# A change to a kernel

A Trainium2 kernel in raw Bass. Each change is traced through the code before it is run; then its result is given, and at the end why.

## The inputs

From the reference program:

~~~python
D_MODEL = 2048
BATCH = 1
SEQ = 256
DEPTH = 1
GRID_W = 64
CTX_LEN = 256
EPS = 1e-6
POOL_GROUPS = 4
POOL_WINDOWS = (2, 4, 8, 16)
POOL_W = D_MODEL // 2
POOL_GC = POOL_W // POOL_GROUPS
POOL_OUT = D_MODEL // POOL_GROUPS
FOUR_GROUPS = 4
FOUR_W = D_MODEL // 2
FOUR_GC = FOUR_W // FOUR_GROUPS
D_SSD = D_MODEL
HEAD_DIM = 64
SSD_HEADS = D_SSD // HEAD_DIM
SSD_GROUPS = 4
HEADS_PER_GROUP = SSD_HEADS // SSD_GROUPS
D_STATE = 128
CONV_W = 5
CHUNK = 128
D_FF = ((8 * D_MODEL // 3 + 255) // 256) * 256
XBC = D_SSD + 2 * SSD_GROUPS * D_STATE
SSD_IN = XBC + 2 * SSD_HEADS
Z_OFF = SSD_IN
POOL_OFF = Z_OFF + D_SSD
FOUR_OFF = POOL_OFF + POOL_W
GATE_OFF = FOUR_OFF + FOUR_W
N_IN = GATE_OFF + 3 * D_MODEL
HG_HEADS = 8
HG_DK = 128
HG_DV = 128
HG_WIDTH = HG_HEADS * HG_DV
HG_CHUNK = 32
ATT_HEADS = 8
ATT_KV_HEADS = 2
HEAD_DIM_2 = 128
ATT_WIDTH = ATT_HEADS * HEAD_DIM_2
WINDOW = 128
ATT_BLOCK = 128
ROPE_THETA = 10000.0
D_MIX = HG_WIDTH + ATT_WIDTH
N_MOD = 6
def setup_inputs(seed=0):
    out = dict(first_inputs(seed))
    for name, value in second_inputs(seed + 1).items():
        if name != "x":
            out[name + "_2"] = value
    return out
def setup_inputs(seed=0):
    import zlib
    import numpy as np
    out = dict(_drawn_inputs(seed))
    spreads = {}
    factors = {'ctx': 5.317,
     'c_ctx': 5.081,
     'b_ada': 4.435,
     'norm_mix_w': 3.353,
     'norm_ffn_w': 3.632,
     'conv_b': 24.079,
     'd_skip': 200.0,
     'ssd_norm_w': 6.153,
     'pool_scale': 6.631,
     'ctx_2': 4.243,
     'b_mod_2': 5.572,
     'norm_mix_g_2': 6.013,
     'norm_ffn_g_2': 3.948,
     'hg_norm_g_2': 7.739,
     'q_norm_g_2': 8.0,
     'k_norm_g_2': 8.0,
     'attn_sink_2': 8.0}
    for name, (base, spread) in spreads.items():
        noise = np.random.default_rng([zlib.crc32(name.encode()), seed]).standard_normal(out[name].shape)
        drawn = base * np.exp(spread * noise) if base else spread * noise
        out[name] = __import__('jax').numpy.asarray(drawn.astype(out[name].dtype))
    for name, factor in factors.items():
        out[name] = (out[name] * factor).astype(out[name].dtype)
    return out
~~~

## The kernel

This version passes the check below. Parts that the changes do not touch are left out, as marked.

~~~python
from contextlib import ExitStack
import concourse.bass as bass
from concourse import mybir
ALU = mybir.AluOpType
ACT = mybir.ActivationFunctionType
AX = mybir.AxisListType
F32 = mybir.dt.float32
F32R = mybir.dt.float32r
P = 128
D = 2048
KT = D // P
T = 256
# ... lines 13 to 16 left out
PIECE = 1024
# ... lines 18 to 20 left out
WAYS = 4
SMALL = {}
def _small(name, n):
# ... lines 24 to 30 stand in the diff
NSMALL = sum(w for _, w in SMALL.values())
QT = KT // 4
FIRST = ("dt", 0), ("conv", 16), ("conv", 17), ("conv", 18), ("conv", 19), ("conv", 0)
# ... lines 34 to 36 left out
WIDTH = {"w_first": len(FIRST) * QT * P, "w_in_s": 2048, "w_in_t": 2048, "w_pool": 1024, "w_fourier": 1024, "w_ssd_out": 2048,
         "w_out": 2048, "w_ffn_gu": 2048, "w_ffn_down": 2816, "w_in2_i": 2048, "w_in2_s": 2048, "w_in2_v": 2048,
         "w_out_2": 1024, "w_gu_2": 2048, "w_down_2": 2816}
# ... lines 40 to 51 stand in the diff
    def step(self):
        while self.jobs:
            if next(self.jobs[0], "end") != "end":
# ... lines 55 to 65 left out
        for _ in self.back:
            pass
    def need(self, layer, j):
        while (layer, j) not in self.modded:
            assert next(self.back, "end") != "end" or (layer, j) in self.modded
# ... lines 71 to 104 left out
def ahead(plan):
    out, n = [], 0
    for b in plan.beats:
        if b[0] in ("use", "early"):
            while n <= min(b[1] + AHEAD * (b[0] == "use"), len(plan.pieces) - 1):
                out.append(("stage", n))
                n += 1
        else:
# ... lines 113 to 128 stand in the diff
        yield
def on_pe(c, k):
# ... lines 131 to 178 left out
def schedule():
    s = Plan()
    silu = set()
    def ssd(g):
# ... lines 183 to 197 left out
        for _ in range(2):
# ... lines 199 to 203 left out
    s.add("ev_conv", s.tiles["conv", 16])
    s.add("ev_conv", s.tiles["conv", 17])
# ... lines 206 to 214 left out
            s.add("ev_conv", s.tiles["conv", m])
        if g == 2:
            s.add("ev_dt", s.tiles["dt", 0])
# ... lines 218 to 230 left out
    s.lins, s.aux = "lin4", "aux_c"
# ... lines 232 to 237 left out
    s.back = mods(s, 0, [2, 3, 4])
# ... lines 239 to 244 left out
        (p, _), = s.cut("w_pool", n)
# ... lines 246 to 255 left out
    s.aux = "aux_2"
# ... lines 257 to 261 left out
    def ffn(layer, gu, down, before, late):
# ... lines 263 to 266 left out
        for half in range(2):
# ... lines 268 to 272 left out
            for m in range(16):
                if m == 0:
                    s.need(layer, 5)
                s.lin("res", (f"down{layer}{half}", m), [(down, m, half)], T)
    def before0():
        s.pace[:] = [3.0, 5.7]
        s.aux = "aux_1"
        def run():
            yield from mods(s, 0, [5])
# ... lines 282 to 288 stand in the diff
    def late0():
        s.pace[0] = 6.5
        s.jobs.append(ctx2())
# ... lines 292 to 308 left out
    s.back = mods(s, 1, [2, 3, 4])
    s.pace[:] = [3.2, 4.2]
    s.aux = "aux_c"
# ... lines 312 to 378 left out
    s.aux = "aux_2"
# ... lines 380 to 386 left out
        s.back = mods(s, 1, [5])
# ... lines 388 to 392 left out
        self.sems, self.count, self.table, self.last, self.dry = {}, {}, {}, {}, True
    def up(self, name, *key, n=1):
        self.count[name] = self.count.get(name, 0) + n
        self.table[(name, *key)] = self.count[name]
        self.last[self.engine] = name, self.count[name]
        return self.sems[name], n
    def at(self, name, *key):
        if name == "fence":
            return [x for n, v in self.table[("fence", *key)].values() for x in (self.sems[n], v)] if not self.dry else []
        if self.dry:
            return self.sems[name], 0
        return self.sems[name], self.table[(name, *key)]
    def fence(self, i):
        self.table.setdefault(("fence", i), {})[self.engine] = self.last[self.engine]
class Blank:
    def __getitem__(self, _):
        return self
    def _none(self, *_, **__):
        return self
    rearrange = bitcast = unsqueeze = to_broadcast = _none
class Buf:
    def __init__(self, t, sem=None, after=None):
        self.t, self.sem, self.holder, self.after = t, sem, None, after
class Slots:
    def __init__(self, marks):
        self.where, self.before, self.left, self.marks = {}, {}, {}, marks
    def claim(self, buf, *key):
        if key not in self.where:
            self.where[key], self.before[key] = buf, buf.holder
            buf.holder = key
        return self.where[key].t
    def take(self, ring, *key):
        if key not in self.where:
            ring.append(ring.pop(0))
            self.claim(ring[-1], *key)
        return self.where[key].t
    def buf(self, *key):
        return Blank() if self.marks.dry and key not in self.where else self.where[key].t
    def sem(self, *key):
        return "raw0" if self.marks.dry and key not in self.where else self.where[key].sem
    def free(self, *key, by):
        self.left[key] = by if isinstance(by, list) else [by]
    def freed(self, *key):
        held = self.before[key]
        marks = self.left.get(held) if held else ([self.where[key].after] if self.where[key].after else [])
        if self.marks.dry:
            return []
        return [x for m in marks for x in self.marks.at(*m)]
class Seen:
    def __init__(self, e):
        self.e, self.seen = e, {}
    def wait_ge(self, *pairs):
        for sem, value in zip(pairs[::2], pairs[1::2]):
            if value > self.seen.get(id(sem), 0):
                self.e.wait_ge(sem, value)
                self.seen[id(sem)] = value
class Dry:
# ... lines 450 to 456 stand in the diff
        if beat[0] not in on:
            continue
        if beat not in live:
            made = on[beat[0]](*beat[1:])
            if made is None:
                continue
            live[beat] = made
        next(live[beat], None)
def build(nc, A, out):
    ctx = ExitStack()
# ... lines 467 to 475 stand in the diff
    M = Marks()
    for name in SEMS:
        M.sems[name] = ctx.enter_context(nc.semaphore(f"s_{name}"))
    up, at = M.up, M.at
    S = Slots(M)
# ... lines 481 to 485 left out
    ident, ones, triF, triB, rotm = (cst[:, i * P:(i + 1) * P] for i in range(5))
    modv = sb("modv", 2 * 8 * 16)
    mv = modv[:, :].rearrange("p (l j k) -> p l j k", l=2, j=8)
    hT = [sb(f"hT{i}", 16 * 512, F32R)[:, :].rearrange("p (k n) -> p k n", k=16) for i in range(2)]
    res = sb("res", 16 * T)
    xR = res[:, :].rearrange("p (k n) -> p k n", k=16)
# ... lines 492 to 498 stand in the diff
    lbv = misc[:, 168:200]
    lb, oml = lbv[:, 0:16], lbv[:, 16:32]
# ... lines 501 to 505 left out
    def carve(n, dt=F32):
        names[0] += 1
        return sb(f"t{names[0]}", n, dt, scopes[-1])[:, :]
# ... lines 509 to 512 left out
    def ring(n, make, after=None):
        return [Buf(make(), None, after) for _ in range(n)]
    banks = [Buf(ctx.enter_context(nc.psum_tensor(f"ps{i}", [P, 512], F32))[:, :]) for i in range(8)]
    rings = {"lin3": banks[0:3], "lin4": banks[0:4], "aux_b": banks[3:5], "aux_c": banks[4:8], "aux_2": banks[4:6], "aux_1": banks[4:5]}
# ... lines 517 to 547 left out
    f1, f2 = ("fence", 1), ("fence", 2)
# ... lines 549 to 551 left out
    poolm = carve(2048).rearrange("p (g t l) -> p g t l", g=4, t=2)
    dft1 = carve3(2, 512)
    dft2 = carve(1024).rearrange("p (c s q) -> p c s q", c=2, s=2)
# ... lines 555 to 565 stand in the diff
    scope()
    vts = ring(2, lambda: carve3(4, T), f4)
    def ffn_memory(after):
        return {"hid": pair(HF, T), "rs": carve(T), "av": carve(16), "tp": ring(4, lambda: carve(T), after),
# ... lines 570 to 584 stand in the diff
    scope()
    KE = [carve3(8, T) for _ in range(2)]
    evq, evg = ring(1, lambda: carve(T), f5), ring(2, lambda: carve(T), f5)
    kk = [carve(512) for _ in range(2)]
    cumc = [carve(T + 1) for _ in range(2)]
# ... lines 590 to 606 left out
    for _ in range(WAYS):
        way_sc.append(carve3(2, 512))
        way_pT.append(carve3(4, T))
        way_qp.append(carve(T))
        way_st.append(carve(16))
    ways = [Buf(i, None, f6) for i in range(WAYS)]
    leave()
# ... lines 614 to 620 stand in the diff
    for i in range(2):
        for n, b in enumerate(F[i]["tp"]):
# ... lines 623 to 630 stand in the diff
    pieces, beats = plan.pieces, ahead(plan)
    def sm(name, i=0, n=None):
        o, w = SMALL[name]
# ... lines 634 to 641 stand in the diff
        return at("used", plan.tiles[kind, idx].last)
    def flat(x):
# ... lines 644 to 648 left out
    def sp(e):
        g = Seen(e)
        M.engine = "sp"
        e.dma_start(small[:, :], A["small"]).then_inc(*up("small_in", n=16))
        e.dma_start(cst[:, :], A["consts"]).then_inc(*up("cst_in", n=16))
        def ada(c, k):
            b = S.take(start_ring, "ada", c, k)
            S.free("ada", c, k, by=("ada_pe", c, k) if on_pe(c, k) else ("ada_v", c, k, 1))
            g.wait_ge(*S.freed("ada", c, k))
            e.dma_start(b, A["w_ada_s"][c, k]).then_inc(*up(S.sem("ada", c, k), "ada", c, k, n=16))
        def stage(p):
            name, idx, lo_, hi_ = pieces[p]
            src = A[name]
            for i in idx:
                src = src[i]
# ... lines 664 to 666 left out
            e.dma_start(b[:, 0:hi_ - lo_], src[:, lo_:hi_]).then_inc(*up(S.sem("raw", p), "raw", p, n=16))
        def store():
            for i in range(4):
                g.wait_ge(*at("res_v", "down11", 4 * i + 3))
                e.dma_start(out[:, i * 1024:(i + 1) * 1024], res[:, i * 1024:(i + 1) * 1024]).then_inc(*up("stored", n=16))
            e.wait_ge(M.sems["stored"], 64)
        run(beats, {"ada": ada, "stage": stage, "store": store})
# ... lines 674 to 686 stand in the diff
            e.dma_start(dft1.rearrange("p t n -> p (t n)"), A["dft1"]).then_inc(*up("dft1_in", n=16))
            e.dma_start(dft2.rearrange("p c s q -> p (c s q)"), A["dft2"]).then_inc(*up("dft2_in", n=16))
            g.wait_ge(*at("ssd_v", "yn", 15))
            e.dma_start(xR, A["xT"]).then_inc(*up("xres_in", n=16))
        def ctx2(_):
            loads = [divmod(n, 4) for n in range(8)]
            for n in range(13):
                for r, i in (loads.pop(0) for _ in range({0: 2, 2: 1, 4: 1, 6: 1, 8: 1, 10: 1, 11: 1}.get(n, 0))):
# ... lines 695 to 697 left out
                    e.dma_start(b, A["ctxT_2"][:, i * PIECE:(i + 1) * PIECE]).then_inc(*up(S.sem("c2", r, i), "c2", r, i, n=16))
                yield
        def hg_in():
            g.wait_ge(*at(*f5))
            for d in range(2):
                e.memset(cumc[d][:, T - d * T:T - d * T + 1], 0.0)
                e.memset(cuml[d][:, d * T:d * T + 1], 0.0)
# ... lines 705 to 711 stand in the diff
        def mm(o, l, r, start=True, stop=True):
            return e.matmul(o, l, r, start=start, stop=stop)
        def rms_sum(bank, sq, name, i, n, of=16):
            if i == 0:
                S.claim(bank, "rms", name)
                S.free("rms", name, by=("norm_v", "var") if name == "n2" else ("norm_a", name))
                g.wait_ge(*S.freed("rms", name))
            g.wait_ge(*at("cst_in"), *at("sq_a", name, i))
            mm(S.buf("rms", name)[:, 0:n], ones, sq(S.buf("sq", name, i)), i == 0, i == of - 1).then_inc(*up("rms_pe", name, i))
            S.free("sq", name, i, by=("rms_pe", name, i))
        wide = lambda n: lambda b: b[:, 0:n]
        def ada(c, k):
# ... lines 724 to 728 left out
            first = k == min(i for i in range(8) if on_pe(c, i))
            g.wait_ge(*S.freed("adaps", c), *at("init_v", "c2"), *at(S.sem("ada", c, k), "ada", c, k))
            for i in range(2):
                ins = mm(bank.t[0:2, :], c2[:, 2 * k + i, :], b[:, i * 512:(i + 1) * 512], first and i == 0, False)
            ins.then_inc(*up("ada_pe", c, k))
        def ada_sum(c):
# ... lines 735 to 739 left out
            ins.then_inc(*up("ada_sum", c))
        def ada_tr(c):
            ps = banks[3 + c % 2].t
            g.wait_ge(*at("start_a", "row", c), *at("cst_in"))
            turn(lambda i: ps[:, 2 * i:2 * i + 2], lambda i: rows[c % 2][0:2, i * P:(i + 1) * P], 4, ident[0:2, 0:2]).then_inc(*up("ada_pe", "tr", c))
        def rms_in(v):
# ... lines 746 to 770 left out
        def inputs(t, k):
# ... lines 772 to 783 left out
            if t.kind == "res" and t.idx[1] == 0:
                stage = t.idx[0]
# ... lines 786 to 793 left out
        def product(t, p, a, b, g0, last):
# ... lines 795 to 814 left out
            if last:
                ins.then_inc(*up("used", p))
        def by_tokens(t, p, a, b, g0, last):
            first, n = {"tok": (2, 2), "vtok": (0, 4)}.get(t.kind) or t.idx[1:]
            per = 512 // t.n
            whi, wlo = S.buf("split", p)[0], S.buf("split", p)[1]
            if a == 0:
                g.wait_ge(*at("lo", p))
# ... lines 823 to 835 left out
            if last:
                ins.then_inc(*up("used", p))
        def pooled(n, i, p):
# ... lines 839 to 841 left out
            g.wait_ge(*S.freed("ps", "pool", m), *at("lo", p), *at("pf_v", "dT", 2 * n + 1))
            ps = S.buf("ps", "pool", m)[:, 0:T]
            for k in range(2):
                c = slice((2 * i + k) * P, (2 * i + k + 1) * P)
                xhi, xlo = dT[0][:, 2 * n + k, :], dT[1][:, 2 * n + k, :]
                mm(ps, wlo[:, c], xhi, k == 0, False)
# ... lines 848 to 862 stand in the diff
            return ins
        def btok(gr):
            S.take(rings["aux_b"], "btok", gr)
            xc, ps = S.buf("xc", 16 + gr), S.buf("btok", gr)
            g.wait_ge(*S.freed("btok", gr), *at("conv_a", 16 + gr))
            turn(lambda i: ps[:, i * P:(i + 1) * P], lambda i: xc[:, i * P:(i + 1) * P], 4).then_inc(*up("tr_pe", "conv", 16 + gr))
        def xtok(m):
            S.take(rings["aux_b"], "xtok", m)
            xc, ps = S.buf("xc", m), S.buf("xtok", m)
            g.wait_ge(*S.freed("xtok", m), *at("conv_a", m))
            turn(lambda i: ps[:, i * P:(i + 1) * P], lambda i: xc[:, i * P:(i + 1) * P], 4).then_inc(*up("tr_pe", "conv", m))
        def dt():
# ... lines 875 to 882 left out
            ins.then_inc(*up("dt_pe", "z"))
# ... lines 884 to 892 left out
            mm(ps2[:, 0:256], ones, dak).then_inc(*up("dt_pe", "sum"))
# ... lines 894 to 900 left out
        def ssd(gr):
# ... lines 902 to 1003 left out
        def ev_res(t):
            stage, m = t.idx
# ... lines 1006 to 1010 left out
        def ctx2(_):
# ... lines 1012 to 1069 left out
        def head_sum(key, w, n):
            S.take(rings["aux_c"], "hn", *key)
            g.wait_ge(*S.freed("hn", *key), *at("at_a", "sq", *key))
            mm(S.buf("hn", *key)[:, 0:n], ones, way_sc[w][:, 0, 0:n]).then_inc(*up("at_pe", "hn", *key))
        def rotate(key, src):
            S.take(rings["aux_c"], "rot", *key)
            g.wait_ge(*S.freed("rot", *key), *at("at_v", "hn", *key))
            mm(S.buf("rot", *key)[:, 0:T], rotm, src).then_inc(*up("at_pe", "rot", *key))
# ... lines 1078 to 1082 left out
        def attend(h):
# ... lines 1084 to 1091 left out
            for i in range(2):
                S.take(rings["aux_c"], "s", h, i)
                g.wait_ge(*S.freed("s", h, i), *at("at_v", "rope", "q", h), *at("at_v", "rope", "k", 0), *at("at_v", "rope", "k", 1))
                mm(S.buf("s", h, i), way_qp[w][:, i * P:(i + 1) * P], S.buf("ev", "kraw", kv)).then_inc(*up("at_pe", "s", h, i))
# ... lines 1096 to 1098 left out
            for i in range(2):
# ... lines 1100 to 1102 left out
                turn(lambda c: ps[:, c * P:(c + 1) * P], lambda c: way_sc[w][:, i, c * P:(c + 1) * P], 4).then_inc(*up("at_pe", "pT", h, i))
            yield
            S.take(rings["aux_c"], "ao", h)
            ps = S.buf("ao", h)[:, 0:T]
            g.wait_ge(*S.freed("ao", h), *at("at_a", "pT", h, 1), *at("val_a", "v", 1))
            for c in range(4):
# ... lines 1109 to 1115 stand in the diff
        g = Seen(e)
        M.engine = "act"
        fn = e.activation
        def square(ring, name, i, x, n, scale=1.0):
            S.take(ring, "sq", name, i)
            g.wait_ge(*S.freed("sq", name, i))
            fn(S.buf("sq", name, i)[:, 0:n], x, ACT.Square, scale=scale).then_inc(*up("sq_a", name, i))
        def root(name, o, n, width, end=15):
# ... lines 1124 to 1133 stand in the diff
            for i in range(4):
                S.take(sqs0, "sq", f"in{v}", i)
                g.wait_ge(*S.freed("sq", f"in{v}", i))
                sq = S.buf("sq", f"in{v}", i).rearrange("p (k n) -> p k n", k=4)
                fn(sq, x[:, 4 * i:4 * i + 4, :], ACT.Square).then_inc(*up("sq_a", f"in{v}", i))
            g.wait_ge(*at("rms_pe", f"in{v}", 3), *at("init_v", "eps"))
            fn(rs, S.buf("rms", f"in{v}")[:, 0:T], ACT.Sqrt, scale=1.0 / D, bias=e_eps).then_inc(*up("norm_a", f"in{v}"))
        def ada_sum(c):
            g.wait_ge(*at("ada_sum", c), *(at("ada_pe", "tr", c - 2) if c > 1 else ()))
            fn(rows[c % 2][0:2, :], banks[3 + c % 2].t[0:2, :], ACT.Copy).then_inc(*up("start_a", "row", c))
        def ada_h(c):
            for v, (x, _, cols) in enumerate(streams):
                g.wait_ge(*at("start_v", "n", v), *at("start_v", "a", c, 1 - v))
                for k in range(2 * c, 2 * c + 2):
                    fn(x[:, k, :], x[:, k, :], ACT.Identity, scale=avec[:, 1 - v, k:k + 1], bias=mv[:, 0, 6 - 6 * v, k:k + 1]).then_inc(
# ... lines 1149 to 1153 left out
        def stage(p):
# ... lines 1155 to 1157 left out
            g.wait_ge(*at(S.sem("raw", p), "raw", p), *S.freed("split", p))
            fn(S.buf("split", p)[0][:, 0:n], S.buf("raw", p)[:, 0:n], ACT.Copy).then_inc(*up("hi", p))
        def silu(m):
# ... lines 1161 to 1163 left out
            fn(CT[:, m - 20:m - 19, :] if m >= 20 else c, c, ACT.Silu, bias=sm("conv_b", m, 1)).then_inc(*up("conv_a", m))
            if 16 <= m < 20:
                g.wait_ge(*at("conv_a", m))
                fn(BT[:, m - 16:m - 15, :], c[:, 1:2, :], ACT.Copy).then_inc(*up("conv_a", "B", m))
        def btok(gr):
            g.wait_ge(*at("tr_pe", "conv", 16 + gr), *at(*f0))
            fn(Btok[:, :, gr * P:(gr + 1) * P], S.buf("btok", gr).rearrange("p (t c) -> p t c", t=4), ACT.Copy).then_inc(*up("tok_a", 16 + gr))
            S.free("btok", gr, by=("tok_a", 16 + gr))
        def xtok(m):
# ... lines 1173 to 1180 left out
        def ev_dt(t):
# ... lines 1182 to 1202 left out
        def ssd(gr):
# ... lines 1204 to 1238 left out
        def ev_z(t):
# ... lines 1240 to 1275 left out
        def ev_res(t):
            stage, m = t.idx
# ... lines 1278 to 1300 left out
        def ctx2(_):
# ... lines 1302 to 1326 left out
        def ev_val(t):
            p, first, n = t.idx
# ... lines 1329 to 1425 left out
        def ev_aq(t):
# ... lines 1427 to 1430 left out
            fn(S.buf("rawq", h), S.buf("ps", t)[:, 0:T], ACT.Copy).then_inc(*up("at_a", "q", h))
            S.free("ps", t, by=("at_a", "q", h))
        def head(key, w, src, came, n):
# ... lines 1434 to 1436 left out
            fn(way_sc[w][:, 0, 0:n], src, ACT.Square).then_inc(*up("at_a", "sq", *key))
            yield
            g.wait_ge(*at("at_pe", "hn", *key), *at("init_v", "eps"))
            fn(way_sc[w][:, 1, 0:n], S.buf("hn", *key)[:, 0:n], ACT.Sqrt, scale=1.0 / P, bias=e_eps).then_inc(*up("at_a", "rs", *key))
# ... lines 1441 to 1445 left out
        def attend(h):
# ... lines 1447 to 1453 left out
            for i in range(2):
# ... lines 1455 to 1457 left out
                fn(sc, sc, ACT.Exp, bias=o[:, b + 1:b + 2], accum_out=o[:, b + 2:b + 3]).then_inc(*up("at_a", "p", h, i))
                fn(o[:, b + 3:b + 4], snk, ACT.Exp, bias=o[:, b + 1:b + 2]).then_inc(*up("at_a", "sink", h, i))
# ... lines 1460 to 1462 left out
            for i in range(2):
                g.wait_ge(*at("at_pe", "pT", h, i))
                fn(way_pT[w][:, :, i * P:(i + 1) * P], S.buf("pT", h, i).rearrange("p (c n) -> p c n", c=4), ACT.Copy).then_inc(*up("at_a", "pT", h, i))
                S.free("pT", h, i, by=("at_a", "pT", h, i))
# ... lines 1467 to 1473 stand in the diff
                    "ev_vtok": ev_vtok, "at_in": at_in, "ev_aq": ev_aq, "keys": keys, "attend": attend, "end": M.fence})
    def dve(e):
        g = Seen(e)
        M.engine = "dve"
        tt, ts = e.tensor_tensor, e.tensor_scalar
        def stt(o, a, s, b, op0, op1):
            return e.scalar_tensor_tensor(out=o, in0=a, scalar=s, in1=b, op0=op0, op1=op1)
        def scaled(o, sc, layer, norm, after=()):
            g.wait_ge(*at("mod_v", "mv", layer, sc), *at("small_in"))
# ... lines 1483 to 1488 left out
        g.wait_ge(*at("silu_a", 1))
        e.tensor_copy(c2[:, :, 0], csil[:, 0, :]).then_inc(*up("init_v", "c20"))
        e.tensor_copy(c2[:, :, 1], csil[:, 1, :]).then_inc(*up("init_v", "c2"))
        def ada(c, k):
# ... lines 1493 to 1495 left out
            g.wait_ge(*at(S.sem("ada", c, k), "ada", c, k))
            for i in range(2):
                for v in range(2):
                    o, cv = accm[c % 2][v], csil[:, v, 2 * k + i:2 * k + i + 1]
                    w = b[:, i * 512:(i + 1) * 512]
                    if len(ks) == 1 and i == 0:
                        g.wait_ge(*(at("ada_sum", c - 2) if c > 1 else ()))
# ... lines 1503 to 1507 left out
        def norm_in(v):
            x, rs, _ = streams[v]
            g.wait_ge(*at("norm_a", f"in{v}"))
            e.reciprocal(rs, rs).then_inc(*up("start_v", "rs", v))
            g.wait_ge(*at("start_v", "rs", v))
            tt(x, x, rs.unsqueeze(1).to_broadcast([P, KT, T]), ALU.mult).then_inc(*up("start_v", "n", v))
        def ada_tr(c):
            pv = banks[3 + c % 2].t[:, 0:8].rearrange("p (j k v) -> p j k v", j=2, k=2)
            ks = slice(2 * c, 2 * c + 2)
            g.wait_ge(*at("ada_pe", "tr", c), *at("small_in"))
            for j in (1, 0):
                for v in range(2):
                    ins = tt(mv[:, 0, j + 6 * v, ks], pv[:, 1 - j, :, v], sm("b_ada", j * 16 + 2 * c, 2), ALU.add)
                ins.then_inc(*up("mod_v", "mv_scale" if j else "mv_first", c))
            g.wait_ge(*at("mod_v", "mv_scale", c))
            for v in range(2):
                stt(avec[:, v, ks], mv[:, 0, 1 + 6 * v, ks], 1.0, sm("norm_mix_w", 2 * c, 2), ALU.add, ALU.mult).then_inc(
                    *up("start_v", "a", c, v))
        def ada_h(c):
# ... lines 1527 to 1530 left out
        def begin():
            g.wait_ge(*at(*f0))
            ts(masks[0], triB, 2.0 ** 30, -2.0 ** 30, ALU.mult, ALU.add)
            ts(masks[1], triF, 2.0 ** 30, -2.0 ** 30, ALU.mult, ALU.add)
            tt(pick, ident[:, 0:64], ident[:, 64:P], ALU.add)
            e.tensor_copy(identR, ident).then_inc(*up("init_v", "identR"))
        def stage(p):
            n = pieces[p][3] - pieces[p][2]
# ... lines 1539 to 1566 stand in the diff
            for i, b in enumerate((Es[0], Es[1], xws[0], xws[1], xws[2])):
                S.claim(b, "z", i)
                S.free("z", i, by=[("dt_v", "dtda"), ("dt_pe", "z")])
            z1 = flat(S.buf("z", 0))
            g.wait_ge(*done(t), *at(*f0), *at("small_in"))
            ts(z1, S.buf("ps", t)[0:64, :], sm("dt_bias")[0:64, :], None, ALU.add).then_inc(*up("dt_v", "z1"))
            S.free("ps", t, by=("dt_v", "z1"))
        def dt():
# ... lines 1575 to 1582 left out
            g.wait_ge(*at("dt_a", "exp"))
# ... lines 1584 to 1634 left out
        def ev_conv(t):
# ... lines 1636 to 1651 left out
        def ssd(gr):
# ... lines 1653 to 1776 left out
        def pooled(n, i, p):
# ... lines 1778 to 1798 left out
        def ev_res(t):
            stage, m = t.idx
# ... lines 1801 to 1842 left out
        def ctx2(_):
# ... lines 1844 to 1922 left out
        def hgrn(h):
# ... lines 1924 to 1927 left out
            def keys_of(d):
                c0, o = cuml[d], 1 if d == 0 else 0
                st = c0[:, 0:T:32] if d == 0 else c0[:, 32:T + 1:32]
# ... lines 1931 to 2003 left out
        def attend(h):
# ... lines 2005 to 2014 left out
            for i in range(2):
                b = 8 * i
                g.wait_ge(*at("at_pe", "s", h, i), *at("am_in"))
                stt(sc[:, i, :], S.buf("s", h, i), P ** -0.5, amask[:, i, :], ALU.mult, ALU.add).then_inc(*up("at_v", "s", h, i))
# ... lines 2019 to 2022 left out
                ts(o[:, b + 1:b + 2], o[:, b:b + 1], snk, -1.0, ALU.max, ALU.mult).then_inc(*up("at_v", "max", h, i))
            yield
            for i in range(2):
                b = 8 * i
                g.wait_ge(*at("at_a", "sink", h, i))
                tt(o[:, b + 4:b + 5], o[:, b + 2:b + 3], o[:, b + 3:b + 4], ALU.add).then_inc(*up("at_v", "den", h, i))
                g.wait_ge(*at("at_v", "den", h, i))
                e.reciprocal(o[:, b + 4:b + 5], o[:, b + 4:b + 5]).then_inc(*up("at_v", "inv", h, i))
                g.wait_ge(*at("at_v", "inv", h, i))
                ts(sc[:, i, :], sc[:, i, :], o[:, b + 4:b + 5], None, ALU.mult).then_inc(*up("at_v", "p", h, i))
# ... lines 2033 to 2035 left out
            g.wait_ge(*at("at_pe", "ao", h))
            e.tensor_copy(sc[:, 0, 0:T], S.buf("ao", h)[:, 0:T]).then_inc(*up("at_v", "o", h))
            S.free("ao", h, by=("at_v", "o", h))
# ... lines 2039 to 2045 stand in the diff
                    "end": M.fence})
    for dry in (True, False):
        M.dry = dry
        M.count = {}
# ... lines 2050 to 2069 left out
def constants():
# ... lines 2071 to 2086 left out
    def box(n, w):
        k = np.arange(n)
        lo, hi = np.clip(k - w // 2, 0, n), np.clip(k + w - w // 2, 0, n)
# ... lines 2090 to 2102 left out
def layout(v):
# ... lines 2104 to 2106 left out
    tile = lambda a: np.ascontiguousarray(a[0].T.reshape(KT, P, T).transpose(1, 0, 2)).reshape(P, KT * T)
    o["xT"], o["ctxT"], o["ctxT_2"] = tile(v["x"]), tile(v["ctx"]), tile(v["ctx_2"])
    small = np.zeros((P, NSMALL), np.float32)
    def put(name, a):
        s, n = SMALL[name]
# ... lines 2112 to 2118 stand in the diff
    put("d_skip", np.broadcast_to(v["d_skip"][0], (P, 32)))
    put("attn_sink_2", np.broadcast_to(v["attn_sink_2"], (P, 8)))
    put("a_log", v["a_log"].reshape(64, 1))
    put("dt_bias", v["dt_bias"].reshape(64, 1))
    o["small"] = small
    def blocks(w, width=P, split=1):
        k, c = w.shape
        b = w.reshape(split, k // P // split, P, c // width, width).transpose(3, 0, 2, 1, 4)
        b = np.ascontiguousarray(b).reshape(c // width, split, P, -1)
        return b[:, 0] if split == 1 else b
    w = v["w_in"][0]
    o["w_in_s"] = blocks(np.concatenate([w[:, 0:3072], w[:, 3136:5184], w[:, 7232:13376]], 1))
    dt_w = blocks(np.concatenate([w[:, 3072:3136], np.zeros((D, 64), np.float32)], 1))[0]
# ... lines 2132 to 2138 stand in the diff
    o["w_pool"] = np.stack([blocks(v["w_pool"][0, g]).transpose(1, 0, 2).reshape(P, 1024) for g in range(4)])
    o["w_ffn_gu"] = np.stack([blocks(v[n][0]) for n in ("w_ffn_gate", "w_ffn_up")])
    o["w_ffn_down"] = blocks(v["w_ffn_down"][0], P, 2)
# ... lines 2142 to 2163 left out
~~~

## The check

Each version is built for the chip and then run in the instruction-level simulator with its race detector on. The run must end, and the outputs must be finite and agree with the reference within bounds. A version can fail by a data race, a semaphore race, a deadlock, NaN or inf, wrong values, a read of memory that it has not written, or a refusal by the build. The simulator fills memory that was never written with NaN and refuses most reads of bytes that still belong to an earlier tile.

## Change 1, to the kernel above

~~~diff
--- before.py
+++ after.py
@@ -24,7 +24,7 @@
     SMALL[name] = (sum(w for _, w in SMALL.values()), n)
 for _n, _w in [("b_ada", 96), ("norm_mix_w", 16), ("norm_ffn_w", 16), ("conv_w", 120), ("conv_b", 24),
                ("d_skip", 32), ("ssd_norm_w", 16), ("pool_scale", 16), ("final_norm_w", 16), ("c", 16),
-               ("c_ctx", 16), ("c_2", 16), ("c_ctx_2", 16), ("b_mod_2", 96), ("norm_mix_g_2", 16),
+               ("c_ctx", 16), ("b_mod_2", 96), ("norm_mix_g_2", 16),
                ("norm_ffn_g_2", 16), ("hg_lb_2", 32), ("hg_norm_g_2", 1), ("q_norm_g_2", 1),
                ("k_norm_g_2", 1), ("attn_sink_2", 8), ("a_log", 1), ("dt_bias", 1)]:
     _small(_n, _w)
@@ -40,12 +40,15 @@
 class Tile:
     def __init__(self, kind, idx, n, total, ring, bank=None):
         self.kind, self.idx, self.n, self.total, self.ring, self.last, self.bank = kind, idx, n, total, ring, None, bank
+CONDS = {(0, 2): 2, (0, 5): 2, (1, 0): 2, (1, 2): 1, (1, 5): 2}
+def mod_stage(layer, j):
+    return (layer, j) if (layer, j) in CONDS else (layer, 2 if j > 1 else 0)
 class Plan:
     def __init__(self):
         self.beats, self.pieces, self.tiles = [], [], {}
         self.jobs, self.posts, self.turns = [], [], False
         self.pace, self.flow = [2.0, 5.0], [0.0, 0.0]
-        self.back, self.modded = iter(()), set()
+        self.back, self.modded, self.cond = iter(()), set(), {}
         self.lins, self.aux = "lin3", "aux_b"
     def add(self, *beat):
         self.beats.append(beat)
@@ -113,16 +116,35 @@
             out.append(b)
     return out
 def mods(s, layer, js):
-    for j in js:
-        for half in range(2):
-            for k in range(KT):
-                s.add("mod", layer, j, half, k)
-                yield
-            yield
-            s.add("modsum", layer, j, half, s.aux)
-        s.modded.add((layer, j))
-        if j < 2:
-            s.modded.add((layer, j + 6))
+    both = CONDS[mod_stage(layer, js[0])]
+    nv = 2 if js[0] < 2 else 1
+    if nv == 2:
+        order = [(j, 0) for j in js] + [(j, 1) for j in js[::-1]]
+    else:
+        order = [(j, (n + i) % 2 if both < 2 else i) for n, j in enumerate(js) for i in range(2)]
+    held, seen = [None] * (both // nv), set()
+    for j, half in order:
+        if half not in held:
+            for i in range(len(held)):
+                h = (half + i) % 2
+                held[i] = h
+                for v in range(nv):
+                    s.add("cond", layer, v, h, j)
+            yield
+            yield
+            for h in held:
+                for v in range(nv):
+                    s.add("cond_silu", layer, v, h, j)
+                    s.cond[layer, v, h] = j
+            yield
+        for m in range(KT):
+            s.add("mod", layer, j, half, m, j not in seen, tuple(s.cond[layer, v, half] for v in range(nv)))
+            yield
+        if j in seen:
+            s.modded.add((layer, j))
+            if j < 2:
+                s.modded.add((layer, j + 6))
+        seen.add(j)
 def segments(s, n, *beat):
     for _ in range(n):
         s.add(*beat)
@@ -282,7 +304,7 @@
             yield from mods(s, 1, [0, 1])
         s.back = run()
     def ctx2():
-        s.need(1, 1)
+        s.need(1, 0)
         for i in range(13):
             s.add("ctx2", 0)
             yield
@@ -450,7 +472,7 @@
     def _none(self, *_, **__):
         return self
     then_inc = wait_ge = matmul = transpose = activation = tensor_tensor = tensor_scalar = _none
-    scalar_tensor_tensor = tensor_copy = reciprocal = memset = tensor_reduce = tensor_tensor_scan = dma_start = _none
+    scalar_tensor_tensor = tensor_copy = reciprocal = memset = tensor_reduce = tensor_tensor_reduce = tensor_tensor_scan = dma_start = _none
 def run(beats, on):
     live = {}
     for beat in beats:
@@ -467,9 +489,9 @@
     with ctx:
         program(nc, A, out, ctx)
 SEMS = ("small_in cst_in x_in ctx_in raw0 raw1 raw2 raw3 st0 st1 st2 st3 st4 st5 st6 st7 w0 w1 poolm_in dft1_in dft2_in xres_in "
-        "rc_in rs_in am_in stored zero hi lo used pool_mm ada_pe ada_sum rms_pe mods_pe tr_pe dt_pe ssd_pe pf_pe hg_pe at_pe "
+        "rc_in rs_in cond0 cond1 am_in stored zero hi lo used pool_mm ada_pe ada_sum rms_pe tr_pe dt_pe ssd_pe pf_pe hg_pe at_pe "
         "init_v ada_v mod_v start_v conv_v dt_v ssd_v pf_v merge_v res_v norm_v ffn_v hg_v at_v mat_v "
-        "silu_a start_a sq_a conv_a tok_a dt_a ssd_a z_a pf_a gate_a norm_a ffn_a val_a hg_a at_a").split()
+        "cond_a silu_a start_a sq_a conv_a tok_a dt_a ssd_a z_a pf_a gate_a norm_a ffn_a val_a hg_a at_a").split()
 def program(nc, A, out, ctx):
     def sb(name, n, dt=F32, stack=ctx):
         return stack.enter_context(nc.sbuf_tensor(name, [P, n], dt))
@@ -492,7 +514,7 @@
     misc = sb("misc", 200)
     e_eps = misc[:, 0:1]
     av64 = misc[0:64, 1:2]
-    csil = misc[:, 16:80].rearrange("p (v k) -> p v k", v=4)
+    csil = misc[:, 16:48].rearrange("p (v k) -> p v k", v=2)
     c2 = misc[:, 80:112].rearrange("p (k v) -> p k v", v=2)
     avec = misc[:, 112:144].rearrange("p (v k) -> p v k", v=2)
     sel = misc[:, 144:148].rearrange("p (v w) -> p v w", v=2)
@@ -555,11 +577,11 @@
     abs_ = ring(2, lambda: carve3(2, 512), f1)
     leave()
     gt = ring(4, lambda: carve(T), f2)
-    mod_rings, accs = {}, {}
-    def mod_memory(stage, after, n, n_acc):
+    mod_rings, cond_rings = {}, {}
+    def mod_memory(stage, after, n):
         mod_rings[stage] = [Buf(carve(PIECE), f"w{i}", after) for i in range(n)]
-        accs[stage] = [carve(PIECE) for _ in range(n_acc)]
-    mod_memory((0, 2), f2, 2, 1)
+        cond_rings[stage] = [Buf(carve(PIECE), f"cond{i}", after) for i in range(CONDS[stage])]
+    mod_memory((0, 2), f2, 2)
     merged = carve3(16, T)
     leave()
     f3, f4, f5, f6, f7 = (("fence", i) for i in range(3, 8))
@@ -570,15 +592,15 @@
                 "sq": ring(3, lambda: carve(T), after)}
     scope()
     F = [ffn_memory(f3), None]
-    mod_memory((0, 5), f3, 2, 2)
-    mod_rings[1, 0], accs[1, 0] = mod_rings[0, 5], accs[0, 5]
-    c2sq = ring(1, lambda: carve(PIECE), f3)
+    mod_memory((0, 5), f3, 2)
+    mod_rings[1, 0], cond_rings[1, 0] = mod_rings[0, 5], cond_rings[0, 5]
+    c2sq = ring(1, lambda: carve(PIECE), ("mod_v", 0, 1, 0, 1, KT - 1))
     c2tmp = [Buf(c2sq[0].t[:, i * T:(i + 1) * T], None, ("norm_a", "c2")) for i in range(2)]
     c2rs = carve(T)
     rs3 = mod_rings[0, 5][0].t[:, 0:T]
     leave()
     scope()
-    mod_memory((1, 2), f5, 2, 1)
+    mod_memory((1, 2), f5, 2)
     cat = carve3(8, T)
     rs2 = cat[:, 7, :]
     evf = [ring(2, lambda: carve(512), f5) for _ in range(2)]
@@ -614,7 +636,7 @@
     leave()
     scope()
     F[1] = ffn_memory(f7)
-    mod_memory((1, 5), f7, 2, 1)
+    mod_memory((1, 5), f7, 2)
     leave()
     leave()
     ffn_tmp = [[Buf(b.t, None, after) for b in F[i]["tp"]] for i, after in ((0, f3), (1, f7))]
@@ -623,8 +645,6 @@
             b.after = ("norm_v", f"ffn{i}", 12 + n)
     n2_tmp = [Buf(b.t, None, f4) for b in F[0]["tp"]]
     sq_rings = {"out": gt[0:3], "down01": F[0]["sq"], "n2": F[0]["sq"], "out2b": [Buf(b.t, None, ("fence", 8)) for b in rawq]}
-    acc_bufs = {st: [Buf(a, None, f) for a in accs[st]] for st, f in (((0, 2), f2), ((0, 5), f3), ((1, 2), f5), ((1, 5), f7))}
-    acc_bufs[1, 0] = acc_bufs[0, 5]
     CTX, LAT, ALL = slice(0, T), slice(T, 512), slice(0, 512)
     streams = ((cin, rstd0[:, 0:T], CTX), (xR, rstd0[:, T:2 * T], LAT))
     plan = schedule()
@@ -634,8 +654,6 @@
         return small[:, o + i:o + i + (w - i if n is None else n)]
     def bc(ap, n=64):
         return ap.unsqueeze(2).to_broadcast([P, ap.shape[1], n])
-    def mod_stage(layer, j):
-        return (layer, j) if (layer, j) in mod_rings else (layer, 2 if j > 1 else 0)
     def done(t):
         return at("used", t.last)
     def done_of(kind, idx):
@@ -674,13 +692,18 @@
     def pool(e):
         g = Seen(e)
         M.engine = "pool"
-        def mod(layer, j, half, k):
-            w = A["w_ada"] if layer == 0 else A["w_mod_2"]
-            b = S.take(mod_rings[mod_stage(layer, j)], "mod", layer, j, half, k)
-            S.free("mod", layer, j, half, k, by=("mod_v", "acc2" if j < 2 else "acc", layer, j, half, k))
-            a = j * D + half * PIECE
-            g.wait_ge(*S.freed("mod", layer, j, half, k))
-            e.dma_start(b, w[k * P:(k + 1) * P, a:a + PIECE]).then_inc(*up(S.sem("mod", layer, j, half, k), layer, j, half, k, n=16))
+        def mod(layer, j, half, m, first, cond):
+            b = S.take(mod_rings[mod_stage(layer, j)], "mod", layer, j, half, m)
+            S.free("mod", layer, j, half, m, by=("mod_v", len(cond) - 1, layer, j, half, m))
+            g.wait_ge(*S.freed("mod", layer, j, half, m))
+            src = A["w_mod_2"][j, half, m] if layer else A["w_ada_r"][j - 2, half, m]
+            e.dma_start(b, src).then_inc(*up(S.sem("mod", layer, j, half, m), layer, j, half, m, n=16))
+            for v, n in enumerate(cond):
+                S.free("cond", layer, v, half, n, by=("mod_v", v, layer, j, half, m))
+        def cond(layer, v, half, j):
+            b = S.take(cond_rings[mod_stage(layer, j)], "cond", layer, v, half, j)
+            g.wait_ge(*S.freed("cond", layer, v, half, j))
+            e.dma_start(b, A["conds"][2 * layer + v, half]).then_inc(*up(S.sem("cond", layer, v, half, j), layer, v, half, j, n=16))
         def pf_load():
             g.wait_ge(*at(*f1))
             e.dma_start(poolm.rearrange("p g t l -> p (g t l)"), A["poolm"]).then_inc(*up("poolm_in", n=16))
@@ -705,7 +728,7 @@
             for d in range(2):
                 ins = e.memset(KE[d], 0.0)
             ins.then_inc(*up("zero"))
-        run(beats, {"mod": mod, "pf_load": pf_load, "ctx2": ctx2, "hg_in": hg_in})
+        run(beats, {"mod": mod, "cond": cond, "pf_load": pf_load, "ctx2": ctx2, "hg_in": hg_in})
     def pe(e):
         g = Seen(e)
         M.engine = "pe"
@@ -848,15 +871,6 @@
                 mm(ps, whi[:, c], xhi, False, False)
                 ins = mm(ps, whi[:, c], xlo, False, k == 1)
             ins.then_inc(*(up("used", p) if i == 3 else up("pool_mm", m)))
-        def modsum(layer, j, half, ring):
-            for i in range(2 if j < 2 else 1):
-                S.take(rings[ring], "mods", layer, j, half, i)
-                acc = accs[mod_stage(layer, j)][i]
-                g.wait_ge(*S.freed("mods", layer, j, half, i), *at("mod_v", "acc2" if i else "acc", layer, j, half, KT - 1))
-                ps = S.buf("mods", layer, j, half, i)
-                for m in range(8):
-                    ins = mm(ps[:, m:m + 1], acc[:, m * P:(m + 1) * P], ones[:, 0:1])
-                ins.then_inc(*up("mods_pe", layer, j, half, i))
         def turn(ps, src, n, idn=ident):
             for i in range(n):
                 ins = e.transpose(ps(i), src(i), idn)
@@ -1109,7 +1123,7 @@
                 v = S.buf("ev", "v", c // 2)[:, c % 2 * T + kv * P:c % 2 * T + (kv + 1) * P]
                 ins = mm(ps, v, way_pT[w][:, c, :], c == 0, c == 3)
             ins.then_inc(*up("at_pe", "ao", h))
-        run(beats, {"ada": ada, "ada_sum": ada_sum, "ada_tr": ada_tr, "rms_in": rms_in, "mm": product, "pool": pooled, "modsum": modsum, "btok": btok, "xtok": xtok, "dt": dt, "ssd": ssd,
+        run(beats, {"ada": ada, "ada_sum": ada_sum, "ada_tr": ada_tr, "rms_in": rms_in, "mm": product, "pool": pooled, "btok": btok, "xtok": xtok, "dt": dt, "ssd": ssd,
                     "pool_fourier": pool_fourier, "ev_res": ev_res, "ctx2": ctx2, "norm2": norm2, "hgrn": hgrn,
                     "keys": keys, "attend": attend, "end": M.fence})
     def act(e):
@@ -1124,10 +1138,14 @@
             g.wait_ge(*at("rms_pe", name, end), *at("init_v", "eps"))
             fn(o, S.buf("rms", name)[:, 0:n], ACT.Sqrt, scale=1.0 / width, bias=e_eps).then_inc(*up("norm_a", name))
         g.wait_ge(*at("small_in"))
-        for v, name in enumerate(("c", "c_ctx", "c_2", "c_ctx_2")):
+        for v, name in enumerate(("c", "c_ctx")):
             fn(csil[:, v, :], sm(name), ACT.Silu).then_inc(*up("silu_a", v))
         e.dma_start(xR, A["xT"]).then_inc(*up("x_in", n=16))
         e.dma_start(cin, A["ctxT"]).then_inc(*up("ctx_in", n=16))
+        def cond_silu(layer, v, half, j):
+            b = S.buf("cond", layer, v, half, j)
+            g.wait_ge(*at(S.sem("cond", layer, v, half, j), layer, v, half, j))
+            fn(b, b, ACT.Silu).then_inc(*up("cond_a", layer, v, half, j))
         def rms_in(v):
             x, rs, _ = streams[v]
             g.wait_ge(*at("x_in" if v else "ctx_in"))
@@ -1467,7 +1485,7 @@
             yield
             g.wait_ge(*at("at_v", "o", h), *done_of("vtok", 0))
             fn(hT[0][:, 8 + h, CTX], way_sc[w][:, 0, 0:T], ACT.Copy).then_inc(*up("at_a", "cat", 8 + h))
-        run(beats, {"rms_in": rms_in, "ada_sum": ada_sum, "ada_h": ada_h, "stage": stage, "silu": silu, "btok": btok, "xtok": xtok, "ev_dt": ev_dt, "dt": dt, "ssd": ssd, "ev_z": ev_z,
+        run(beats, {"cond_silu": cond_silu, "rms_in": rms_in, "ada_sum": ada_sum, "ada_h": ada_h, "stage": stage, "silu": silu, "btok": btok, "xtok": xtok, "ev_dt": ev_dt, "dt": dt, "ssd": ssd, "ev_z": ev_z,
                     "ev_tok": ev_tok, "pool_fourier": pool_fourier, "ev_gate": ev_gate, "ev_res": ev_res, "ffn_in": ffn_in,
                     "ev_gate_f": ev_gate_f, "ev_up_f": ev_up_f, "ctx2": ctx2, "norm2": norm2, "ev_val": ev_val, "hg_lb": hg_lb,
                     "ev_fg": ev_fg, "hg_gates": hg_gates, "ev_hq": ev_hq, "ev_hgg": ev_hgg, "hgrn": hgrn, "ev_kraw": ev_kraw,
@@ -1539,28 +1557,22 @@
             hi, lo = S.buf("split", p)[0], S.buf("split", p)[1]
             g.wait_ge(*at("hi", p))
             tt(lo[:, 0:n], S.buf("raw", p)[:, 0:n], hi[:, 0:n].bitcast(F32), ALU.subtract).then_inc(*up("lo", p))
-        def mod(layer, j, half, k):
-            b, st = S.buf("mod", layer, j, half, k), mod_stage(layer, j)
-            g.wait_ge(*at(S.sem("mod", layer, j, half, k), layer, j, half, k))
-            for i in range(2 if j < 2 else 1):
-                acc, cv, key = accs[st][i], csil[:, 2 * layer + i, k:k + 1], ("acc", "acc2")[i]
-                if k == 0:
-                    g.wait_ge(*at("silu_a", 3))
-                    S.claim(acc_bufs[st][i], "macc", layer, j, half, i)
-                    S.free("macc", layer, j, half, i, by=("mods_pe", layer, j, half, i))
-                    g.wait_ge(*S.freed("macc", layer, j, half, i))
-                    ins = ts(acc, b, cv, None, ALU.mult)
-                else:
-                    g.wait_ge(*at("mod_v", key, layer, j, half, k - 1))
-                    ins = stt(acc, b, cv, acc, ALU.mult, ALU.add)
-                ins.then_inc(*up("mod_v", key, layer, j, half, k))
-        def modsum(layer, j, half, _):
-            bias = "b_ada" if layer == 0 else "b_mod_2"
-            for i in range(2 if j < 2 else 1):
-                g.wait_ge(*at("mods_pe", layer, j, half, i), *at("small_in"))
-                tt(mv[:, layer, j + 6 * i, 8 * half:8 * half + 8], S.buf("mods", layer, j, half, i)[:, 0:8],
-                   sm(bias, j * 16 + 8 * half, 8), ALU.add).then_inc(*up("mod_v", "mv" if half else "mv0", layer, j + 6 * i))
-                S.free("mods", layer, j, half, i, by=("mod_v", "mv" if half else "mv0", layer, j + 6 * i))
+        unread = []
+        def mod(layer, j, half, m, first, cond):
+            b, bias = S.buf("mod", layer, j, half, m), "b_mod_2" if layer else "b_ada"
+            g.wait_ge(*at("small_in"), *at(S.sem("mod", layer, j, half, m), layer, j, half, m))
+            for v, n in enumerate(cond):
+                o = mv[:, layer, j + 6 * v, m:m + 1]
+                g.wait_ge(*at("cond_a", layer, v, half, n))
+                if v < len(cond) - 1:
+                    g.wait_ge(*(at("mod_v", 0, *unread) if unread else at(*f3)))
+                    unread[:] = layer, j, half, m
+                if not first:
+                    g.wait_ge(*at("mod_v", v, layer, j, 1 - half, m))
+                e.tensor_tensor_reduce(c2sq[0].t if v < len(cond) - 1 else b, b, S.buf("cond", layer, v, half, n), 1.0,
+                                       sm(bias, j * 16 + m, 1) if first else o, ALU.mult, ALU.add, o).then_inc(*up("mod_v", v, layer, j, half, m))
+                if not first and m == KT - 1:
+                    M.table["mod_v", "mv", layer, j + 6 * v] = M.table["mod_v", v, layer, j, half, m]
         def ev_dt(t):
             S.claim(Es[2], "z", 5)
             S.free("z", 5, by=("dt_pe", "acsT"))
@@ -2039,7 +2051,7 @@
             g.wait_ge(*at("at_a", "cat", 8 + h))
             tt(hT[1][:, 8 + h, CTX], sc[:, 0, 0:T], hT[0][:, 8 + h, CTX].bitcast(F32), ALU.subtract).then_inc(*up("at_v", "cat", 8 + h))
         run(beats, {"ada": ada, "norm_in": norm_in, "ada_tr": ada_tr, "ada_h": ada_h, "begin": begin,
-                    "stage": stage, "mod": mod, "modsum": modsum, "ev_dt": ev_dt, "dt": dt, "ev_conv": ev_conv, "ssd": ssd,
+                    "stage": stage, "mod": mod, "ev_dt": ev_dt, "dt": dt, "ev_conv": ev_conv, "ssd": ssd,
                     "pool_fourier": pool_fourier, "pool": pooled, "ev_four": lambda t: gated(t, 1), "ev_ssdout": lambda t: gated(t, 2),
                     "merge": merge, "ev_res": ev_res, "ffn_in": ffn_in, "ev_up_f": ev_up_f, "ctx2": ctx2, "norm2": norm2, "x3": x3,
                     "hg_lb": hg_lb, "hg_gates": hg_gates, "hgrn": hgrn, "at_in": at_in, "keys": keys, "attend": attend,
@@ -2112,7 +2124,7 @@
         small[0:a.shape[0], s:s + n] = a
     col = lambda a: a.reshape(-1, P).T
     for n in ("b_ada", "norm_mix_w", "norm_ffn_w", "conv_b", "ssd_norm_w", "pool_scale", "final_norm_w", "c", "c_ctx",
-              "c_2", "c_ctx_2", "b_mod_2", "norm_mix_g_2", "norm_ffn_g_2", "hg_lb_2", "hg_norm_g_2", "q_norm_g_2",
+              "b_mod_2", "norm_mix_g_2", "norm_ffn_g_2", "hg_lb_2", "hg_norm_g_2", "q_norm_g_2",
               "k_norm_g_2"):
         put(n, col(v[n][0:1] if n == "hg_norm_g_2" else v[n]))
     put("conv_w", v["conv_w"][0].reshape(5, 24, P).transpose(2, 1, 0).reshape(P, 120))
@@ -2132,7 +2144,9 @@
     first = np.stack([dt_w if kind == "dt" else o["w_in_s"][m] for kind, m in FIRST])
     o["w_first"] = first.reshape(len(FIRST), P, 4, 2, 2 * P).transpose(2, 1, 3, 0, 4).reshape(4, P, -1)
     o["w_in_t"] = blocks(w[:, 5184:7232], 512, 4)
-    o["w_ada"], o["w_mod_2"] = v["w_ada"][0], v["w_mod_2"][0]
+    by_rows = lambda w: w.reshape(2, PIECE, -1, KT, P).transpose(2, 0, 3, 4, 1)
+    o["w_ada_r"], o["w_mod_2"] = by_rows(v["w_ada"][0][:, 2 * D:]), by_rows(v["w_mod_2"][0])
+    o["conds"] = np.stack([np.broadcast_to(v[n].reshape(2, 1, PIECE), (2, P, PIECE)) for n in ("c", "c_ctx", "c_2", "c_ctx_2")])
     w = v["w_ada"][0].reshape(8, 2, P, 6, 8, 256)[:, :, :, 0:2]
     o["w_ada_s"] = w[:, :, :, ::-1].transpose(4, 0, 2, 1, 3, 5).reshape(8, 8, P, PIECE)
     o["w_ssd_out"], o["w_out"], o["w_fourier"] = (blocks(v[n][0]) for n in ("w_ssd_out", "w_out", "w_fourier"))
~~~

### Trace

1. The hunks, in order.
   - SMALL: `c_2` and `c_ctx_2` go, 32 columns less.
   - `CONDS` and a module-level `mod_stage`; `Plan.cond` added.
   - `mods`: new beats `cond` and `cond_silu`, new `mod` arguments, `modsum` gone.
   - `ctx2` needs (1,0) instead of (1,1).
   - `Dry` learns `tensor_tensor_reduce`.
   - SEMS: `cond0`, `cond1`, `cond_a` in, `mods_pe` out.
   - `csil` shrinks to two vectors.
   - Memory: `cond_rings` replace `accs`; `c2sq` gets a new `after`; `acc_bufs` goes.
   - Pool: `mod` loads transposed weights, `cond` loads broadcast conditions.
   - PE: `modsum` removed. ACT: two silus, `cond_silu`. DVE: `mod` as multiply-and-reduce.
   - Layout: `w_ada_r`, `w_mod_2`, `conds`.

2. The plan for (0,[2,3,4]). `both`=2, `nv`=1, so `held` has two entries and the order is (2,0),(2,1),(3,0),(3,1),(4,0),(4,1). At (2,0) both halves are loaded under keys (0,0,0,2) and (0,0,1,2), and never again. `mod_stage(0,3)` is not in `CONDS` and gives (0,2), so all three j use the right rings. For (0,[5]) both halves are loaded with j=5.

3. The plan for (1,[0,1]). `held` has one entry and the order is (0,0),(1,0),(1,1),(0,1). Half 0 is loaded for v=0 and v=1 with j=0; at (1,1) half 1 is loaded with j=1. (0,1) reuses it through `s.cond[1, v, 1]` = 1. (1,1) is marked `modded` first, (1,0) last. `need(1, 0)` therefore drains all of it, and the final `next` that ends the generator satisfies the `or` of its assert.

4. The plan for (1,[2,3,4]) with one slot. The order is (2,0),(2,1),(3,1),(3,0),(4,0),(4,1). Loads are half 0 (j=2), half 1 (j=2), half 0 (j=3), half 1 (j=4): four distinct keys. Each take after the first finds the earlier holder, whose `free` was last set by that holder's final `mod`, m=15. Can the single slot be overwritten early? `g.wait_ge(*S.freed("cond", layer, v, half, j))` waits for `("mod_v", 0, ..., 15)` of the previous use, so no.

5. Does the condition path deadlock? Pool `cond` waits for DVE mods of earlier beats; ACT waits for that DMA; DVE `mod` waits for `cond_a` of an earlier beat. Every wait points backward in beat order. The first DMA of a stage also waits for a fence, or in (1,0) for the earlier holder. Formerly the first `mod` beat of the generator had DVE waiting on a DMA that waited for the same fence. `cond` now stands at that place and `cond_silu` two yields later, so ACT meets it no sooner relative to the fence. No cycle appears.

6. Semaphores. A ring slot owns `w0`/`w1` or `cond0`/`cond1`, and its next DMA waits until the consumer of the last one is done. For a condition: the DMA raises `cond0` by 16, ACT waits and raises `cond_a`, DVE waits and raises `mod_v`, pool waits on that. Two DMAs on one such semaphore are thus never in flight inside a stage. Across stages the fence, or the earlier holder for (1,0), intervenes. The Trainium skill's DMA page asks for one semaphore per in-flight slot, which this keeps.

7. DVE `mod`, one condition: m=0, first half. It waits for the weight DMA and `cond_a`, multiplies `b` by the condition, writes the product over `b`, and reduces into `mv[:, layer, j, 0:1]` with the bias as seed. The second half is seeded by `o` and waits for `at("mod_v", v, layer, j, 1 - half, m)`. That closes the same-engine read-after-write which the Trainium skill's Vector engine page says the drain does not cover. m=15 of the second half records `"mv"`; `mod_v` rises in program order, so this count covers columns 0 to 14 too.

8. Two conditions. v=0 reads `b` and writes `c2sq[0].t`; v=1 reads `b` and overwrites it. Is `b` destroyed before v=0 reads it? v=0 is earlier in the DVE queue, and ScalarE/VectorE queues are strict FIFO; the Vector engine page adds that the next op does not start until the pipeline empties, unless it is one not held. The overwrite is of the same addresses, streamed in the same order, at a whole instruction's distance. In the values the hazard likely does not materialise; whether the detector accepts the pair is not shown by this. Pool releases `b` on `len(cond) - 1` = 1, the later op.

9. The scratch `c2sq`. The first use waits on f3, later uses on `("mod_v", 0, *unread)`, the previous scratch write. Who uses it next? `ctx2` squares, with `after` = `("mod_v", 0, 1, 0, 1, KT - 1)`. The keys are v, layer, j, half, m, so this is v=0 of (0,1), m=15, by step 3 the last scratch write. The tag matches the reversed order exactly.

10. Ordering of j=0 after j=1 in layer 1: could a reader that waits only for `"mv"` of j=1 read j=0 too soon? `scaled` waits for its own `sc`; the readers of the shifts are left out. All these mods precede `ctx2` beats on DVE, so an ACT read that follows a later DVE increment is covered. A direct wait on the wrong key cannot be seen.

11. Values. `by_rows` reshapes (2048, n) to (half, 1024, j, m, p) and transposes to (j, half, m, p, k). `A["w_ada_r"][j - 2, half, m]` is [128,1024] and matches column j·2048 + m·128 + p. `conds` is (4, 2, 128, 1024), indexed `2 * layer + v`, in the order the old `csil` had. Bias column `j * 16 + m` is below 96. ACT applies Silu in place before use. `mv` row j+6v reaches 7 at most, of 8.

12. Operands. Every operand is fp32 in SBUF on partition 0. The seed is [P,1]. The signature of `tensor_tensor_reduce` and whether its seed may be an access pattern are not settled by the printed lines; the Trainium skill does not say. `csil[:, 0:2]` still has its writers, and `c2` waits for `silu_a` 1.

13. Space. Stage (0,5) trades two accumulators for two conditions, (1,2) one for one. (0,2) and (1,5) grow by 4 KiB each, while `small` loses 128 bytes. The totals cannot be formed. The single slot in (1,2) suggests the sizes were chosen against the limit.

14. Removed waits. PE loses `mods` banks in the aux rings; the remaining claims still wait on their own holders. `mods_pe` has no printed reader left, and the reuse it guarded, of the accumulators, is gone.

15. No fault was found. The riskiest new access is the scratch write into `c2sq`, closed by `("mod_v", 0, 1, 0, 1, KT - 1)` and the `unread` wait. What remains open is the builder's acceptance of the new instruction, the space in two scopes, and unseen readers of `mv`. The forecast is that the version passes.

Verdict before the run: it passes the check (chance of passing: 77 in 100).

### Result

The version passed the check. It also gave the right result on a Trainium2 chip.

## Why change 1 passed

A near version failed with a data race:

~~~text
RaceCondition: Single-core race (core 0)
WRITE(t85) without proper synchronization with prior op WRITE(t85) which is DVE instruction #1466, but this WRITE is only synchronized with DVE instructions through #1463.
Prior Instruction I-31040 : DVE TENSOR_TENSOR_REDUCE wait:S[s_w1]>=1040 out=[dt.float32@t85_set:[[1024, 128], [1, 1024]], dt.float32@modv_set+129:[[256, 128], [1, 1]]] in=[dt.float32@t82_set:[[1024, 128], [1, 1024]], dt.float32@t83_set:[[1024, 128], [1, 1024]], dt.float32@small_set+385:[[557, 128], [1, 1]], 1] isa_opcode=174 verify=True op_name=TENSOR_TENSOR_REDUCE rd1_en=True subdim=0 shape=CustomDveShape.TTSS imm2=0.0 row=1 perf_max=0 stateful=False 
[cut]
~~~

From that version to this one:

~~~diff
--- before.py
+++ after.py
@@ -305,5 +305,5 @@
         s.back = run()
     def ctx2():
-        s.need(1, 1)
+        s.need(1, 0)
         for i in range(13):
             s.add("ctx2", 0)
@@ -1558,4 +1558,5 @@
             g.wait_ge(*at("hi", p))
             tt(lo[:, 0:n], S.buf("raw", p)[:, 0:n], hi[:, 0:n].bitcast(F32), ALU.subtract).then_inc(*up("lo", p))
+        unread = []
         def mod(layer, j, half, m, first, cond):
             b, bias = S.buf("mod", layer, j, half, m), "b_mod_2" if layer else "b_ada"
@@ -1565,5 +1566,6 @@
                 g.wait_ge(*at("cond_a", layer, v, half, n))
                 if v < len(cond) - 1:
-                    g.wait_ge(*at(*f3))
+                    g.wait_ge(*(at("mod_v", 0, *unread) if unread else at(*f3)))
+                    unread[:] = layer, j, half, m
                 if not first:
                     g.wait_ge(*at("mod_v", v, layer, j, 1 - half, m))
~~~

The riskiest place is the two-condition pass of layer 1. For v=0 each product goes to one scratch tile, `c2sq[0].t`, rewritten on every `mod` beat. The order is kept by `at("mod_v", 0, *unread)`, which waits for the previous scratch write.

The near version waited there only on `at(*f3)`. Its message names instruction #1466, a TENSOR_TENSOR_REDUCE writing t85 and `modv_set+129`. That is layer 1 (128), j=0, m=1, with bias column 385 = 384 + 1 as seed. Its wait `s_w1>=1040` is use 65 of `w1`, after 48 in (0,2) and 16 in (0,5).

The second write is not named; it is likely the v=0 write of m=2. Its `w0` load waited only for m=0's last reduction, so that load did not cover m=1's scratch write; the message has DVE synchronized only "through #1463", short of #1466. DVE queue order did not count as synchronization for the checker. That rule comes from the message; the Vector engine page separately says that the drain does not make a same-engine read-after-write safe. Harm on the chip from this write pair was not run, and nothing reads the scratch products.

The end of the scratch is kept by the tag `("mod_v", 0, 1, 0, 1, KT - 1)`, the last scratch write in the order (0,0),(1,0),(1,1),(0,1).

The trace in hindsight. The forecast was right. Step 9 decided it: it names the `unread` wait as the guard on the shared scratch and matches the `after` tag to the reversed order. Step 8's same-queue argument does not settle the overwrite of `b` after a read, since DVE queue order did not count as synchronization for the checker; the near version shows that write after write on the scratch needs a wait that covers it, which step 9 supplies. Step 10 rested on left-out readers of `mv`, step 13 on totals that cannot be formed, and step 12 left the new instruction's acceptance open. The pass settles, for the build and this check, the space, the instruction and the values; the right result on the chip settles that the instruction runs there.

To carry over. When a reduction's unwanted elementwise output goes to one shared scratch tile, check that a wait or an explicit drain before each write covers the previous write, as a wait on that write's own semaphore value does, since a wait on an older fence or on another buffer's load need not cover it.
